# A change to a kernel

A Trainium2 kernel in Tile for eight cores. Each change is traced through the code before it is run; then its result is given, and at the end why.

## The inputs

From the reference program:

~~~python
D_MODEL = 1024
BATCH = 1
SEQ = 512
DEPTH = 1
EPS = 1e-6
POOL_WINDOWS = (2, 4, 8, 16)
POOL_GROUPS = 4
POOL_WIDTH = D_MODEL // 2
POOL_GROUP_DIM = POOL_WIDTH // POOL_GROUPS
DN_HEADS = 8
DN_HEAD_DIM = 128
DN_WIDTH = DN_HEADS * DN_HEAD_DIM
CONV_WIDTH = 4
CHUNK = 64
PEER_HEADS = 8
N_KEYS = 128
N_EXPERTS = N_KEYS * N_KEYS
PEER_TOPK = 16
PEER_HALF = 128
PEER_QUERY_DIM = 2 * PEER_HALF
PEER_BLOCK = 64
SPLIT_POINTS = (
    POOL_WIDTH,
    POOL_WIDTH + 3 * DN_WIDTH,
    POOL_WIDTH + 4 * DN_WIDTH,
    POOL_WIDTH + 4 * DN_WIDTH + DN_HEADS,
    POOL_WIDTH + 4 * DN_WIDTH + 2 * DN_HEADS,
    POOL_WIDTH + 4 * DN_WIDTH + 2 * DN_HEADS + D_MODEL,
)
IN_COLS = POOL_WIDTH + 4 * DN_WIDTH + 2 * DN_HEADS + 2 * D_MODEL
kernel_name = "hybrid_pool_deltanet_peer_block"
_drawn_inputs = setup_float32
def setup_float32(seed: int = 0) -> dict:
    key = jax.random.key(0)
    ks = jax.random.split(key, 20)
    f32 = jnp.float32
    def nrm(k, shape, scale):
        return scale * jax.random.normal(k, shape, f32)
    def gain(k, shape):
        return 1.0 + 0.05 * jax.random.normal(k, shape, f32)
    dt = jnp.exp(jax.random.uniform(ks[7], (DEPTH, DN_HEADS), f32, math.log(1e-3), math.log(1e-1)))
    dt_bias = dt + jnp.log(-jnp.expm1(-dt))
    a_log = jnp.log(jax.random.uniform(ks[8], (DEPTH, DN_HEADS), f32, 1.0, 16.0))
    return {
        "x": jax.random.normal(ks[0], (BATCH, SEQ, D_MODEL), f32),
        "mix_norm_w": gain(ks[1], (DEPTH, D_MODEL)),
        "w_in": nrm(ks[2], (DEPTH, D_MODEL, IN_COLS), D_MODEL ** -0.5),
        "pool_w": nrm(ks[3], (DEPTH, POOL_GROUPS, POOL_GROUP_DIM, POOL_GROUP_DIM), POOL_GROUP_DIM ** -0.5),
        "pool_scale": 1.0 + 0.1 * jax.random.normal(ks[4], (DEPTH, POOL_WIDTH), f32),
        "conv_w": nrm(ks[5], (DEPTH, CONV_WIDTH, 3 * DN_WIDTH), CONV_WIDTH ** -0.5),
        "a_log": a_log,
        "dt_bias": dt_bias,
        "dn_norm_w": gain(ks[6], (DEPTH, DN_HEAD_DIM)),
        "w_pool_up": nrm(ks[9], (DEPTH, POOL_WIDTH, D_MODEL), POOL_WIDTH ** -0.5),
        "w_dn_up": nrm(ks[10], (DEPTH, DN_WIDTH, D_MODEL), DN_WIDTH ** -0.5),
        "w_mix_out": nrm(ks[11], (DEPTH, D_MODEL, D_MODEL), D_MODEL ** -0.5),
        "ffn_norm_w": gain(ks[12], (DEPTH, D_MODEL)),
        "peer_w_query": nrm(ks[13], (DEPTH, D_MODEL, PEER_HEADS * PEER_QUERY_DIM), D_MODEL ** -0.5),
        "peer_keys_1": nrm(ks[14], (DEPTH, PEER_HEADS, N_KEYS, PEER_HALF), PEER_HALF ** -0.5),
        "peer_keys_2": nrm(ks[15], (DEPTH, PEER_HEADS, N_KEYS, PEER_HALF), PEER_HALF ** -0.5),
        "peer_down": nrm(ks[16], (DEPTH, N_EXPERTS, D_MODEL), D_MODEL ** -0.5),
        "peer_up": nrm(ks[17], (DEPTH, N_EXPERTS, D_MODEL), PEER_HEADS ** -0.5),
        "final_norm_w": gain(ks[18], (D_MODEL,)),
    }
def setup_float32(seed=0):
    import zlib
    import numpy as np
    out = dict(_drawn_inputs(seed))
    spreads = {}
    factors = {}
    for name, (base, spread) in spreads.items():
        noise = np.random.default_rng([zlib.crc32(name.encode()), seed]).standard_normal(out[name].shape)
        drawn = base * np.exp(spread * noise) if base else spread * noise
        out[name] = __import__('jax').numpy.asarray(drawn.astype(out[name].dtype))
    for name, factor in factors.items():
        out[name] = (out[name] * factor).astype(out[name].dtype)
    return out
def setup_inputs():
    return {k: jnp.asarray(v).astype(jnp.bfloat16) for k, v in setup_float32(0).items()}
~~~

## The kernel

This version passes the check below. Parts that the changes do not touch are left out, as marked.

~~~python
from collections import deque
import ml_dtypes
import numpy as np
import concourse.bass as bass
import concourse.tile as tile
from concourse import mybir
from concourse.kernels.custom_comms.mesh import tile_mesh_einops_device
F32 = mybir.dt.float32
BF = mybir.dt.bfloat16
U32 = mybir.dt.uint32
ALU = mybir.AluOpType
ACT = mybir.ActivationFunctionType
AX = mybir.AxisListType
ET = mybir.EngineType
NC = 8
GROUPS = [list(range(NC))]
T = 512
D = 1024
TO = T // NC
EPS = 1e-6
NEG = -3.0e38
RECTS = ((0, 1, 16), (1, 1, 8), (2, 2, 5), (4, 4, 3), (8, 8, 1))
NCAND = sum(n * m for _, n, m in RECTS)
LEVELS = (2, 4, 8, 16, 32, 64, 128)
def input_shard_spec():
    return {}
def const_tables():
    i = np.arange(128)
    def bd(b):
        return (i[:, None] // b == i[None, :] // b).astype(np.float32)
    cb = [bd(b) - bd(b // 2) for b in LEVELS]
    triu = (i[:, None] <= i[None, :]).astype(np.float32)
# ... lines 33 to 43 left out
    pt = pt.transpose(0, 2, 1, 3).reshape(NC * 128, 384)
    return (pt.astype(ml_dtypes.bfloat16), np.concatenate(cb, 1).astype(ml_dtypes.bfloat16),
            np.concatenate(cf, 1).astype(np.float32), sel.astype(ml_dtypes.bfloat16))
def kernel(tc: tile.TileContext, ins: dict, outs: list) -> None:
    with tc.manual_schedule(engines={ET.PE, ET.Activation, ET.DVE}):
        body(tc, ins, outs)
def body(tc, ins, outs):
    nc = tc.nc
    out = outs[0][0]
    pid = nc.partition_id()
    V, S, G, PE = nc.vector, nc.scalar, nc.gpsimd, nc.tensor
    act = S.activation
# ... lines 56 to 59 left out
    t_sel = nc.inline_tensor(c_sel, name="c_sel")
    x_d = ins["x"][0]
    w_in = ins["w_in"][0].rearrange("(k p) n -> p k n", p=128)
    with tc.tile_pool(name="cst", bufs=1) as cst, \
         tc.tile_pool(name="ps", bufs=5, space=bass.MemoryType.PSUM) as psp, \
         tc.tile_pool(name="ps2", bufs=3, space=bass.MemoryType.PSUM) as psq:
        def pst(shape=(128, 512), dt=F32):
            return psp.tile(list(shape), dt, name="ps", tag="ps")
        s2 = tc.tile_pool(name="s2", bufs=1, side="right")
        s2p = s2.__enter__()
        e1_cm = tc.tile_pool(name="e1", bufs=1, side="right")
        e1 = e1_cm.__enter__()
        sw = tc.tile_pool(name="sw", bufs=1, side="right")
        swp = sw.__enter__()
        ep_cm = tc.tile_pool(name="ep", bufs=1)
        ep = ep_cm.__enter__()
        ident = cst.tile([128, 128], BF, name="ident")
        ones_b = cst.tile([128, 512], BF, name="ones_b")
        ones_m = ones_b[:, 0:128]
        V.memset(ones_b[:], 1.0)
        rows = e1.tile([8, 128], BF, name="rows")
        rowc = e1.tile([12, 128], BF, name="rowc")
        rows2 = e1.tile([21, 128], BF, name="rows2")
        x_sb = e1.tile([128, 4, D], BF, name="x_sb", tag="x_sb")
        wh = {key: e1.tile([128, 8, n], BF, name="wh", tag=f"wh{key}")
              for key, n in (("K", 128), ("V", 128), ("Q", 128), ("Z", 128), ("0", 128), ("1", 128), ("P", 66))}
        adt = ep.tile([128, 2], BF, name="adt")
        S.dma_start(out=rows[:], in_=ins["mix_norm_w"][0].rearrange("(k p) -> k p", p=128))
        W2, WF, PSC, DNW = 0, 8, 16, 20
        for i in range(4):
            nc.sync.dma_start(out=x_sb[:, i, :], in_=x_d[i * 128:(i + 1) * 128, :])
        with tc.manual_schedule(engines={ET.Pool}):
            G.memset(ident[:], 1.0)
            G.affine_select(out=ident[:], in_=ident[:], compare_op=ALU.is_equal, fill=0.0,
                            base=0, pattern=[[-1, 128]], channel_multiplier=1)
            G.dma_start(out=adt[:, 0:1], in_=ins["a_log"][0:1, bass.ds(pid, 1)].partition_broadcast(128))
            G.dma_start(out=adt[:, 1:2], in_=ins["dt_bias"][0:1, bass.ds(pid, 1)].partition_broadcast(128))
            for j in range(3):
                G.dma_start(out=rowc[4 * j:4 * j + 4, :],
                            in_=ins["conv_w"][0][:, bass.ds(pid * 128 + 1024 * j, 128)])
            Pz = ep.tile([128, 7, 4, 64], F32, name="Pz")
            G.memset(Pz[:].rearrange("p a b c -> p (a b c)"), 0.0)
        S.preload_act_table_set("natural_log_exp_and_others")
        HB = 512
        def ldw(key, c, o=0, n=128):
            nc.sync.dma_start(out=wh[key][:, :, o:o + n], in_=w_in[:, :, bass.ds(c, n)])
        ldw("P", pid * 64, 0, 64)
        ldw("P", pid + HB + 4096, 64, 1)
        ldw("P", pid + HB + 4104, 65, 1)
        ldw("K", pid * 128 + HB + 1024)
        cf = ep.tile([128, 2, 128], F32, name="cf")
        nc.sync.dma_start(out=cf[:].rearrange("p a b -> p (a b)"), in_=t_f[:, :])
        triu_f, nu = cf[:, 0, :], cf[:, 1, :]
        ldw("Q", pid * 128 + HB)
        mk = ep.tile([128, 7, 128], BF, name="mk")
        nc.sync.dma_start(out=mk[:].rearrange("p a b -> p (a b)"), in_=t_mk[:, :])
        ldw("V", pid * 128 + HB + 2048)
        ldw("Z", pid * 128 + HB + 3072)
        for j in range(2):
            ldw(str(j), pid * 128 + HB + 4112 + 1024 * j)
        ptab = ep.tile([128, 3, 128], BF, name="ptab")
        nc.sync.dma_start(out=ptab[:].rearrange("p a b -> p (a b)"), in_=t_pt[bass.ds(pid * 128, 128), :])
        G.dma_start(out=rows2[W2:W2 + 8, :], in_=ins["ffn_norm_w"][0].rearrange("(k p) -> k p", p=128))
        G.dma_start(out=rows2[WF:WF + 8, :], in_=ins["final_norm_w"].rearrange("(k p) -> k p", p=128))
        G.dma_start(out=rows2[PSC:PSC + 4, :], in_=ins["pool_scale"][0].rearrange("(k p) -> k p", p=128))
        G.dma_start(out=rows2[DNW:DNW + 1, :], in_=ins["dn_norm_w"][0:1, :])
        downT = cst.tile([128, 8, 16, 128], BF, name="downT")
        hT = cst.tile([128, 8, TO], F32, name="hT")
        x2 = cst.tile([128, 8, 8, TO], BF, name="x2")
        xn2 = cst.tile([128, 8, TO], BF, name="xn2")
        eps_t = cst.tile([128, 1], F32, name="eps_t")
        epq = cst.tile([128, 1], F32, name="epq")
        e16 = cst.tile([128, 1], F32, name="e16")
        wq = cst.tile([128, 8, 256], BF, name="wq")
        keysT = cst.tile([128, 2, 128], BF, name="keysT")
        sel = cst.tile([128, TO], BF, name="sel")
# ... lines 136 to 138 left out
        TT = [ep.tile([128, 384], BF, name=f"TT{n}") for n in range(4)]
        Tm = [t_[:, 0:128] for t_ in TT]
        Tt = [t_[:, 128:256] for t_ in TT]
        dnup = swp.tile([128, 8, D], BF, name="dnup")
        plup = swp.tile([128, 4, D], BF, name="plup")
        plw = swp.tile([64, 8, 128], BF, name="plw")
        mixw = swp.tile([128, 8, D], BF, name="mixw")
        xo = s2p.tile([TO, D], BF, name="xo")
        kst = s2p.tile([128, 2, 128], BF, name="kst")
        dn_d = ins["peer_down"][0].rearrange("(a b) d -> a b d", b=128)
        dsts = {}
        def load_dn(q4, ap):
            nc.sync.dma_start(out=ap, in_=dn_d[:, bass.ds(pid * 16 + q4, 1), :].rearrange("a b d -> a (b d)"))
            dsts[q4] = ap
        def load_early():
            nc.sync.dma_start(out=dnup[:], in_=ins["w_dn_up"][0].rearrange("(k p) n -> p k n", p=128))
            nc.sync.dma_start(out=mixw[:], in_=ins["w_mix_out"][0].rearrange("(k p) n -> p k n", p=128))
            xa = e1.tile([128, 4, D], BF, name="xa", tag="x_sb")
            for q4 in range(4):
                load_dn(q4, xa[:, q4, :])
            nc.sync.dma_start(out=wq[:], in_=ins["peer_w_query"][0].rearrange("(k p) n -> p k n", p=128)[:, :, bass.ds(pid * 256, 256)])
        def load_wh():
            for q4, key in enumerate("KQVZ01"):
                t_ = e1.tile([128, 8, 128], BF, name="xw", tag=f"wh{key}")
                load_dn(4 + q4, t_[:].rearrange("p k c -> p (k c)"))
        nc.sync.dma_start(out=plup[:], in_=ins["w_pool_up"][0].rearrange("(k p) n -> p k n", p=128))
        nc.sync.dma_start(out=plw[:], in_=ins["pool_w"][0].rearrange("g (h p) d -> p (g h) d", p=64))
        nc.sync.dma_start(out=xo[:], in_=x_d[bass.ds(pid * TO, TO), :])
        nc.sync.dma_start(out=kst[:, 0:1, :], in_=ins["peer_keys_1"][0].rearrange("h k c -> k h c")[:, bass.ds(pid, 1), :])
        nc.sync.dma_start(out=kst[:, 1:2, :], in_=ins["peer_keys_2"][0].rearrange("h k c -> k h c")[:, bass.ds(pid, 1), :])
        nc.sync.dma_start(out=sel[:], in_=t_sel[bass.ds(pid * 128, 128), :])
        pend = deque()
        nxt_unit = [0]
        def bg(n, engs="VA", pool="q", lag=1):
            for u in range(n):
# ... lines 174 to 177 left out
                if pool == "q":
                    p = psq.tile([128, 4, 128], BF, name="psd", tag="psd")
                else:
                    p = pst([128, 4, 128], BF)
                for k in range(4):
                    kk = 4 * hh + k
                    PE.transpose(p[:, k, :], dst[:, kk * 128:(kk + 1) * 128], ident[:])
                def evac(e, p=p, q4=q4, hh=hh):
                    (V.tensor_copy if e == "V" else S.copy)(downT[:, 4 * hh:4 * hh + 4, q4, :], p[:])
                pend.append((evac, engs[nxt_unit[0] % len(engs)]))
                nxt_unit[0] += 1
                while len(pend) > lag:
                    f, e = pend.popleft()
                    f(e)
        def bg_flush():
            while pend:
                f, e = pend.popleft()
                f(e)
        def warm(n):
            for _ in range(n):
                p = psq.tile([128, 512], F32, name="psd", tag="psd")
                PE.matmul(p[:], ones_m, ones_b[:], start=True, stop=True)
        vecs = e1.tile([128, 8], F32, name="vecs")
        vecc = e1.tile([128, 12], F32, name="vecc")
        vec2 = cst.tile([128, 21], F32, name="vec2")
        ss1 = e1.tile([128, 4], F32, name="ss1")
        rs1 = e1.tile([128, 4], F32, name="rs1")
        mh = ep.tile([128, 4], F32, name="mh")
        V.memset(mh[:], -0.5)
        xT = e1.tile([128, 8, T], BF, name="xT")
        pre = e1.tile([128, 3, T + 4], BF, name="pre")
        V.memset(pre[:, :, 0:4], 0.0)
        bin1 = ep.tile([128, 8, 3, TO], BF, name="bin1")
        bout1 = s2p.tile([128, 8, 3, TO], BF, name="bout1")
        V.memset(bin1[64:128, :, 2, :], 0.0)
        def ssq(i, a):
            junk = e1.tile([128, D], BF, name="junk", tag="scr", bufs=2)
            if a:
                act(junk[:], x_sb[:, i, :], ACT.Square, accum_out=ss1[:, i:i + 1])
            else:
                V.scalar_tensor_tensor(junk[:], x_sb[:, i, :], 1.0, x_sb[:, i, :], ALU.mult, ALU.mult,
                                       accum_out=ss1[:, i:i + 1])
        xb = {}
        def xtr(i):
            half, i2 = divmod(i, 2)
            for kk in range(2):
                if i2 == 0:
                    xb[half, kk] = pst([128, 4, 256], BF)
                for k in range(4):
                    PE.transpose(xb[half, kk][:, k, i2 * 128:(i2 + 1) * 128],
                                 x_sb[:, i, (4 * kk + k) * 128:(4 * kk + k + 1) * 128], ident[:])
        def xevac(half, engs="VAVAVAVA"):
            for e, kx in zip(engs, (0, 4, 1, 5, 2, 6, 3, 7)):
                dst = xT[:, kx, half * 256:(half + 1) * 256]
                src = xb[half, kx // 4][:, kx % 4, :]
                if e == "V":
                    V.tensor_scalar(dst, src, vecs[:, kx:kx + 1], None, ALU.mult)
                else:
                    act(dst, src, ACT.Copy, scale=vecs[:, kx:kx + 1])
        def rows_t(src, n, dst):
            p = psq.tile([128, n], BF, name="psd", tag="psd")
            PE.transpose(p[:], src[:], ident[:n, :n])
            V.tensor_copy(dst[:], p[:])
        warm(4)
        xtr(0)
        for n in range(4):
            V.tensor_copy(TT[n][:, 0:256].rearrange("p (a c) -> p a c", a=2), ident[:].unsqueeze(1).to_broadcast([128, 2, 128]))
        ssq(0, False)
        ssq(1, True)
        warm(1)
        rows_t(rows, 8, vecs)
        xtr(1)
        xevac(0)
        warm(1)
        xtr(2)
        warm(1)
        xtr(3)
        xevac(1, "VAVAVAVV")
        ssq(2, False)
        ssq(3, True)
        rows_t(rowc, 12, vecc)
        act(rs1[:], ss1[:], ACT.Ln, scale=1.0 / D, bias=eps_t[:])
        act(rs1[:], rs1[:], ACT.Exp, scale=-0.5)
        diag = e1.tile([128, 12, 128], BF, name="diag")
        def build_diag(j, eng):
            eng.tensor_tensor(diag[:, 4 * j:4 * j + 4, :], ident[:].unsqueeze(1).to_broadcast([128, 4, 128]),
                              vecc[:, 4 * j:4 * j + 4].unsqueeze(2).to_broadcast([128, 4, 128]), ALU.mult)
        build_diag(1, G)
        build_diag(0, G)
        build_diag(2, G)
        load_early()
        bag = {}
        pba = pst([128, 4, 66])
        def pba_mm(n):
            for k in range(8):
                PE.matmul(pba[:, n, :], xT[:, k, n * 128:(n + 1) * 128], wh["P"][:, k, :], start=k == 0, stop=k == 7)
        def proj_items(key, wkey, pool=None):
            def one(k):
                if k == 0:
                    bag[key] = pst([128, T]) if pool else psq.tile([128, T], F32, name="psd", tag="psd")
                PE.matmul(bag[key][:], wh[wkey][:, k, :], xT[:, k, :], start=k == 0, stop=k == 7)
            return [lambda k=k: one(k) for k in range(8)]
        def conv_items(key, j, pool=None):
            def one(t):
                if t == 0:
                    bag[key] = pst([128, T]) if pool else psq.tile([128, T], F32, name="psd", tag="psd")
                PE.matmul(bag[key][:], diag[:, 4 * j + t, :], pre[:, j, 1 + t:1 + t + T], start=t == 0, stop=t == 3)
            return [lambda t=t: one(t) for t in range(4)]
        def run(fs):
            for f in fs:
                f()
        warm(2)
        pba_mm(0)
        pba_mm(1)
        warm(2)
        pba_mm(2)
        pba_mm(3)
        adf = ep.tile([128, 2], F32, name="adf")
        ba = ep.tile([128, 4, 2], F32, name="ba")
        plT = ep.tile([128, 4, 64], BF, name="plT")
        beta = ep.tile([128, 4], F32, name="beta")
        al = ep.tile([128, 4], F32, name="al")
        ab = ep.tile([128, 4], F32, name="ab")
        gg = ep.tile([128, 4], F32, name="gg")
        ea = ep.tile([128, 1], F32, name="ea")
        rs1b = e1.tile([128, 4, 128], BF, name="rs1b")
        rs1c = e1.tile([128, 4, 128], BF, name="rs1c")
        rs1e = e1.tile([128, 4], F32, name="rs1e")
        V.tensor_copy(rs1b[:], rs1[:].unsqueeze(2).to_broadcast([128, 4, 128]))
        V.tensor_tensor(rs1e[:], rs1[:], rs1b[:, :, 0], ALU.subtract)
        V.tensor_copy(rs1c[:], rs1e[:].unsqueeze(2).to_broadcast([128, 4, 128]))
        V.tensor_copy(adf[:], adt[:])
        V.tensor_tensor(ba[:], pba[:, :, 64:66], rs1[:].unsqueeze(2).to_broadcast([128, 4, 2]), ALU.mult)
        V.tensor_scalar(al[:], ba[:, :, 1], adf[:, 1:2], None, ALU.add)
        V.scalar_tensor_tensor(ab[:], al[:], -1.0, al[:], ALU.mult, ALU.min)
        run(proj_items("k", "K", 1))
# ... lines 314 to 320 left out
        rsb = e1.tile([128, T], F32, name="rsb")
        act(rsb[:], prs[:], ACT.Copy)
        act(ea[:], adf[:, 0:1], ACT.Exp)
        act(ab[:], ab[:], ACT.Exp)
# ... lines 325 to 327 left out
        def evac_pre(j, p):
            V.tensor_tensor(pre[:, j, 4:], p[:], rsb[:], ALU.mult)
        def f2(name):
            return ep.tile([128, T], F32, name=name, tag="f2", bufs=4)
        def tanh_half(p):
            th = f2("th")
            act(th[:], p[:], ACT.Tanh, scale=0.5)
            return th
        QT = ep.tile([128, T], BF, name="QT")
        KT = ep.tile([128, T], BF, name="KT")
        VT = ep.tile([128, T], BF, name="VT")
        evac_pre(1, bag["k"])
        V.scalar_tensor_tensor(gg[:], al[:], 0.0, ab[:], ALU.max, ALU.add)
        V.tensor_scalar(gg[:], gg[:], ea[:], -1.0, ALU.mult, ALU.mult)
        gbc = f2("gbc")
        V.tensor_copy(gbc[:].rearrange("p (n c) -> p n c", n=4), gg[:].unsqueeze(2).to_broadcast([128, 4, 128]))
        V.tensor_tensor(plT[:], pba[:, :, 0:64], rs1[:].unsqueeze(2).to_broadcast([128, 4, 64]), ALU.mult)
        V.tensor_scalar(beta[:], beta[:], 1.0, None, ALU.add)
        V.reciprocal(beta[:], beta[:])
        run(conv_items("ck", 1, 1))
# ... lines 348 to 351 left out
        pgc = psq.tile([128, 4], F32, name="psd", tag="psd")
# ... lines 353 to 356 left out
        ngc = ep.tile([128, 4], F32, name="ngc")
# ... lines 358 to 360 left out
        Eb = ep.tile([128, T], BF, name="Eb")
        for n in range(4):
            c = slice(n * 128, (n + 1) * 128)
            V.scalar_tensor_tensor(Eu[:, c], pgb[:, c], ngc[:, n:n + 1], nu, ALU.add, ALU.min)
        V.scalar_tensor_tensor(KT[:], thk[:], 1.0, pck[:], ALU.add, ALU.mult)
        act(Eb[:], Eu[:], ACT.Exp)
        egc = ep.tile([128, T], BF, name="egc")
        glast = ep.tile([128, 4], F32, name="glast")
        sqk = ep.tile([128, T], BF, name="sqk", tag="sq", bufs=2)
        act(sqk[:], KT[:], ACT.Square)
        pkk = pst()
        for n in range(4):
            c = slice(n * 128, (n + 1) * 128)
            PE.matmul(pkk[:, c], KT[:, c], KT[:, c], start=True, stop=True)
        run(vi[4:8])
# ... lines 376 to 378 left out
        def m4(a):
            return a.unsqueeze(1).to_broadcast([128, 4, 128])
        def v4(a):
            return a.rearrange("p (n c) -> p n c", c=128)
        Lt = ep.tile([128, T], BF, name="Lt")
        Lof = ep.tile([128, 7, T], BF, name="Lof")
        V.tensor_tensor(Lt[:], pkk[:], Eb[:], ALU.mult)
        ksum = ep.tile([128, 4], F32, name="ksum")
        r2k = ep.tile([128, 4], F32, name="r2k")
        nb2 = ep.tile([128, 4], F32, name="nb2")
        rk = ep.tile([128, 4], F32, name="rk")
        vsc = ep.tile([128, 4], F32, name="vsc")
        def lof(eng, li):
            eng.tensor_tensor(v4(Lof[:, li, :]), v4(Lt[:]), m4(mk[:, li, :]), ALU.mult)
# ... lines 393 to 395 left out
        act(egc[:], pgb[:], ACT.Exp)
        V.tensor_scalar(ksum[:], pks[:], 4.0 * EPS, None, ALU.add)
        V.reciprocal(r2k[:], ksum[:])
        V.scalar_tensor_tensor(nb2[:], r2k[:], -1.0, beta[:], ALU.mult, ALU.mult)
        V.tensor_copy(glast[:], pgb[:].rearrange("p (n c) -> p n c", c=128)[:, :, 127])
        G.tensor_tensor(rk[:], ksum[:], mh[:], ALU.pow)
        work = deque()
        def pe_item(f):
            work.append((True, f))
        def x_item(f):
            work.append((False, f))
        def fill(n):
            while work and (n > 0 or not work[0][0]):
                is_pe, f = work.popleft()
                f()
                n -= is_pe
        Pb = Pz[:].rearrange("p a b c -> p (a b c)").bitcast(BF).rearrange("p (a b c) -> p a b c", a=7, b=4)
        bank = {}
        def half(a, par, w):
            return a.rearrange("p (g two w) -> p g two w", two=2, w=w)[:, :, par, :]
        def both(n, w):
            a = TT[n][:, 0:2 * (128 + w)].rearrange("p (a c) -> p a c", a=2)[:, :, 0:128]
            return a.rearrange("p a (g two w) -> p a g two w", two=2, w=w)[:, :, :, 0, :]
        def first(li, pair):
            w, last = LEVELS[li] // 2, li == len(LEVELS) - 1
            for n in pair:
                bank[n] = pst([128, 256])
                PE.matmul(bank[n][:, 0:64], Lof[:, li, n * 128:(n + 1) * 128], half(Tm[n], 0, w), start=True, stop=True)
            for n in pair:
                dst = half(Pb[:, li, n, :], 0, w)
                src = bank[n][:, 0:64].rearrange("p (g w) -> p g w", w=w)
                if n < 2:
                    V.tensor_scalar(dst, src, nb2[:, n:n + 1], None, ALU.mult)
                else:
                    act(dst, src, ACT.Copy, scale=nb2[:, n:n + 1])
        def second(li, pair):
            w, last = LEVELS[li] // 2, li == len(LEVELS) - 1
            for n in pair:
                Pn = Pb[:, li, n, :]
                o = [bank[n][:, 128 + 64 * x:192 + 64 * x] for x in range(2)]
                for x in range(1 if last else 0, 2):
                    if n >= 2:
                        PE.matmul(o[x], ident[:], half((Tm, Tt)[x][n], x, w), start=True, stop=False)
                    if x == 0:
                        PE.matmul(o[0], Tt[n], half(Pn, 0, w), start=n < 2, stop=True)
                    else:
                        PE.matmul(o[1], Pn, half(Tt[n], 1, w), start=n < 2, stop=True)
            for n in pair:
                if last:
                    dst = half(Tt[n], 1, w)
                    src = bank[n][:, 192:256].rearrange("p (g w) -> p g w", w=w)
                else:
                    dst = both(n, w)
                    src = bank[n][:, 128:256].rearrange("p (a g w) -> p a g w", a=2, w=w)
                if n < 2:
                    V.tensor_tensor(dst, src, dst, ALU.add)
                else:
                    act(dst, src, ACT.Copy)
        QD = ep.tile([128, T], BF, name="QD")
        At = ep.tile([128, T], BF, name="At")
        Kd = ep.tile([128, T], BF, name="Kd")
        Kb = ep.tile([128, T], BF, name="Kb")
        Vb = ep.tile([128, T], BF, name="Vb")
        kd = ep.tile([128, 4], F32, name="kd")
        be = ep.tile([128, 4], F32, name="be")
        egl = ep.tile([128, 4], F32, name="egl")
        sqq = ep.tile([128, T], BF, name="sqq", tag="sq", bufs=2)
        zz = ep.tile([128, T], BF, name="zz")
        og = ep.tile([128, T], BF, name="og")
        xoT = s2p.tile([128, 8, TO], BF, name="xoT")
        def f_small():
            act(be[:], ngc[:], ACT.Exp, scale=-1.0)
            act(egl[:], glast[:], ACT.Exp)
            V.tensor_tensor(be[:], be[:], nb2[:], ALU.mult)
            V.tensor_tensor(kd[:], glast[:], ngc[:], ALU.add)
            act(kd[:], kd[:], ACT.Exp)
        def psq_tr(key, src, dt=BF):
            bag[key] = p = psq.tile([128, T], dt, name="psd", tag="psd")
            for n in range(4):
                c = slice(n * 128, (n + 1) * 128)
                PE.transpose(p[:, c], src[:, c], ident[:])
        def f_q3():
            V.scalar_tensor_tensor(QT[:], bag["thq"][:], 1.0, bag["q2"][:], ALU.add, ALU.mult)
            G.tensor_tensor(QD[:], QT[:], egc[:], ALU.mult)
            G.tensor_scalar(sqq[:], QT[:], 128.0 * 128.0 * EPS, 0.0, ALU.mult, ALU.add)
            G.tensor_tensor(sqq[:], sqq[:], QT[:], ALU.mult)
        def f_v3():
            V.scalar_tensor_tensor(VT[:], bag["thv"][:], 1.0, bag["cv"][:], ALU.add, ALU.mult)
            V.scalar_tensor_tensor(vsc[:], rk[:], 0.5, beta[:], ALU.mult, ALU.mult)
        def f_vt2(n):
            c = slice(n * 128, (n + 1) * 128)
            act(Vb[:, c], bag["vt"][:, c], ACT.Copy, scale=vsc[:, n:n + 1])
        def f_kt2(n):
            c = slice(n * 128, (n + 1) * 128)
            if n:
                act(Kb[:, c], bag["kt"][:, c], ACT.Copy, scale=be[:, n:n + 1])
            if n < 3:
                act(Kd[:, c], bag["kt"][:, c], ACT.Copy, scale=kd[:, n:n + 1])
        def f_at():
            bag["at"] = p = psq.tile([128, T], F32, name="psd", tag="psd")
            for n in range(4):
                c = slice(n * 128, (n + 1) * 128)
                PE.matmul(p[:, c], KT[:, c], QT[:, c], start=True, stop=True)
        def f_at2():
            V.tensor_tensor(At[:], bag["at"][:], Eb[:], ALU.mult)
        def f_vecs():
            p = psq.tile([128, 21], BF, name="psd", tag="psd")
            PE.transpose(p[:], rows2[:], ident[:21, :21])
            V.tensor_copy(vec2[:], p[:])
            V.tensor_scalar(vec2[:, DNW:DNW + 1], vec2[:, DNW:DNW + 1], 0.5, None, ALU.mult)
        def raw(key):
            t_ = f2("f2t")
            V.tensor_tensor(t_[:], bag[key][:], rsb[:], ALU.mult)
            bag[key + "f"] = t_
        def f_gate(j):
            act(bin1[:, :, j, :], bag[f"g{j}f"][:].rearrange("p (s t) -> p s t", s=8), ACT.Tanh, scale=0.5)
        def f_pool():
            bag["pool"] = p = psq.tile([64, T], F32, name="psd", tag="psd")
            for n in range(4):
                c = slice(n * 128, (n + 1) * 128)
                PE.matmul(p[:, c], plT[:, n, :], ptab[:, min(n, 1), :], start=True, stop=n == 0)
                if n:
                    PE.matmul(p[:, c], plT[:, n - 1, :], ptab[:, 2, :], start=False, stop=True)
        def f_xo():
            pxo = psq.tile([128, 8, TO], BF, name="psd", tag="psd")
            for k in range(8):
                PE.transpose(pxo[:, k, :], xo[:, k * 128:(k + 1) * 128], ident[:TO, :TO])
            V.tensor_copy(xoT[:], pxo[:])
        def f_keys():
            pkt = psq.tile([128, 2, 128], BF, name="psd", tag="psd")
            for half_ in range(2):
                PE.transpose(pkt[:, half_, :], kst[:, half_, :], ident[:])
            S.copy(keysT[:], pkt[:])
        def seq(pes, xs):
            xs = dict(xs)
            for i, f in enumerate(pes):
                pe_item(f)
                if i in xs:
                    x_item(xs[i])
        def later(f, *a):
            return lambda: f(*a)
        work.extend((True, f) for f in [lambda: psq_tr("kt", KT)])
        x_item(f_small)
        seq(conv_items("q2", 0), {1: later(f_kt2, 0), 2: later(f_kt2, 1)})
        x_item(lambda: bag.update(thq=tanh_half(bag["q2"])))
        x_item(lambda: evac_pre(2, bag["v"]))
        seq(proj_items("z", "Z"), {0: later(f_kt2, 2), 2: f_q3, 3: later(f_kt2, 3)})
        seq(conv_items("cv", 2), {})
        x_item(lambda: bag.update(thv=tanh_half(bag["cv"])))
        x_item(later(raw, "z"))
        pe_item(f_at)
        pe_item(f_pool)
        x_item(f_v3)
        x_item(lambda: bag.update(thz=tanh_half_s(bag["zf"])))
        pe_item(lambda: psq_tr("vt", VT))
        x_item(lambda: S.copy(bin1[0:64, :, 2, :], bag["pool"][:].rearrange("p (s t) -> p s t", s=8)))
        x_item(f_at2)
        pe_item(f_vecs)
        for n in range(4):
            x_item(later(f_vt2, n))
        x_item(lambda: V.scalar_tensor_tensor(zz[:], bag["thz"][:], 1.0, bag["zf"][:], ALU.add, ALU.mult))
        seq(proj_items("g0", "0"), {})
        seq(proj_items("g1", "1"), {1: later(raw, "g0"), 2: later(f_gate, 0)})
        x_item(later(raw, "g1"))
        x_item(later(f_gate, 1))
        pe_item(f_xo)
        pe_item(f_keys)
        def tanh_half_s(t_):
            th = f2("thz")
            act(th[:], t_[:], ACT.Tanh, scale=0.5)
            return th
        PA, PB = (0, 2), (1, 3)
        for li in range(len(LEVELS)):
# ... lines 569 to 573 left out
            if li == 0:
                evac_pre(0, bag["q"])
            fill(2 if li else 1)
            second(li, PA)
            first(li, PB)
            fill(2)
        second(len(LEVELS) - 1, PB)
        Wt = [None] * 4
        for n in range(1, 4):
            c = slice(n * 128, (n + 1) * 128)
            pw = pst([128, 128])
            PE.matmul(pw[:], Kb[:, c], Tt[n], start=True, stop=True)
            t_ = ep.tile([128, 128], BF, name="Wt", tag=f"Wt{n}")
            act(t_[:], pw[:], ACT.Copy)
            Wt[n] = t_
        St = ep.tile([128, 128], F32, name="St")
        Sb = None
        oS = ep.tile([128, 3 * 128], F32, name="oS")
        osq = ep.tile([128, T], BF, name="osq", tag="sq2", bufs=1)
        rob = ep.tile([128, T], BF, name="rob", tag="sq3", bufs=1)
        def pv_start(n):
            p = pst([128, 128])
            PE.matmul(p[:], Tt[n], Vb[:, n * 128:(n + 1) * 128], start=True, stop=n == 0)
            return p
        def onorm(c, po, part):
            if part == 0:
                bag["pn"] = pn = psq.tile([128, T], F32, name="psd", tag="psd")
                PE.matmul(pn[:, c], ones_m, sqq[:, c], start=True, stop=False)
                PE.matmul(pn[:, c], ones_m, osq[:, c], start=False, stop=True)
                return
            ro = f2("ro")
            act(ro[:, c], bag["pn"][:, c], ACT.Ln, scale=1.0 / 128, bias=epq[:])
            act(rob[:, c], ro[:, c], ACT.Exp, scale=-0.5)
            V.scalar_tensor_tensor(rob[:, c], rob[:, c], vec2[:, DNW:DNW + 1], zz[:, c], ALU.mult, ALU.mult)
            V.tensor_tensor(og[:, c], po, rob[:, c], ALU.mult)
        def left():
            return len([1 for w_ in work if w_[0]])
        while work and (left() > 14 or not work[0][0]):
            fill(1)
        pvn = pv_start(0)
        for n in range(4):
            c = slice(n * 128, (n + 1) * 128)
            po = pst([128, 128])
            if n:
                PE.matmul(pvn[:], Wt[n][:], Sb[:], start=False, stop=True)
                PE.matmul(po[:], Sb[:], QD[:, c], start=True, stop=False)
            vn = ep.tile([128, 128], BF, name="vn", tag="vn", bufs=2)
            V.tensor_copy(vn[:], pvn[:])
            if n < 3:
                pvn = pv_start(n + 1)
            if n == 3:
                onorm(slice(0, 384), oS[:], 0)
            else:
                fill(2)
            if n < 3:
                pkv = pst([128, 128])
                PE.matmul(pkv[:], Kd[:, c], vn[:], start=True, stop=True)
            PE.matmul(po[:], vn[:], At[:, c], start=n == 0, stop=True)
            if n < 3:
                Sn = ep.tile([128, 128], BF, name="Sb", tag="Sb2", bufs=2)
                if n == 0:
                    V.tensor_copy(Sn[:], pkv[:])
                    S.copy(St[:], pkv[:])
                else:
                    V.scalar_tensor_tensor(Sn[:], St[:], egl[:, n:n + 1], pkv[:], ALU.mult, ALU.add)
                    V.scalar_tensor_tensor(St[:], St[:], egl[:, n:n + 1], pkv[:], ALU.mult, ALU.add)
                Sb = Sn
                act(osq[:, c], po[:], ACT.Square)
                act(oS[:, c], po[:], ACT.Copy)
                fill(100 if n == 2 else 4)
                if n == 2:
                    S.preload_act_table_set("natural_log_exp_and_others")
                    tile_mesh_einops_device(tc, bout1[:].rearrange("p s j t -> p s (j t)"),
                                            bin1[:].rearrange("p s j t -> p (s j t)"),
                                            rearrange="R p (S c) -> S p R c", replica_groups=GROUPS)
        onorm(slice(0, 384), oS[:], 1)
        act(osq[:, 384:], po[:], ACT.Square)
        load_wh()
        onorm(slice(384, 512), po[:], 0)
        ypT = s2p.tile([128, 4, TO], BF, name="ypT")
        pyp = pst([128, 4, TO])
        for g in range(4):
            for h in range(2):
                PE.matmul(pyp[:, g, :], plw[:, 2 * g + h, :], bout1[0:64, 2 * g + h, 2, :], start=h == 0, stop=h == 1)
        onorm(slice(384, 512), po[:], 1)
        V.tensor_tensor(ypT[:], pyp[:], vec2[:, PSC:PSC + 4].unsqueeze(2).to_broadcast([128, 4, TO]), ALU.mult)
        oT = s2p.tile([128, 8, TO], BF, name="oT")
        tile_mesh_einops_device(tc, oT[:], og[:], rearrange="R p (S c) -> S p R c", replica_groups=GROUPS)
        ep_cm.__exit__(None, None, None)
        late_cm = tc.tile_pool(name="late", bufs=1, reuse_waits="tile")
        lp = late_cm.__enter__()
        aT = lp.tile([128, 16, 4, 8, TO // 4], BF, name="aT")
        grs = [lp.tile([128, 8, 16, TO // 4], BF, name=f"gr{i}") for i in range(4)]
        def h4(a, h):
            return a[:, 4 * h:4 * h + 4]
        for q4 in range(10, 16):
            ap = grs[(q4 - 10) // 2][:].rearrange("p r j t -> p (r j t)")[:, (q4 % 2) * D:(q4 % 2) * D + D]
# ... lines 671 to 676 left out
        ya = s2p.tile([128, 8, TO], F32, name="ya", tag="sf", bufs=2)
        V.scalar_tensor_tensor(ya[:], bout1[:, :, 0, :], 1.0, pya[:], ALU.add, ALU.mult)
        yb = s2p.tile([128, 8, TO], F32, name="yb", tag="sf", bufs=2)
        mg = s2p.tile([128, 8, TO], BF, name="mg")
        for h in range(2):
            pyb = pst([128, 4, TO])
            for m in range(4 * h, 4 * h + 4):
                for k in range(8):
                    PE.matmul(pyb[:, m - 4 * h, :], dnup[:, k, m * 128:(m + 1) * 128], oT[:, k, :], start=k == 0, stop=k == 7)
            V.scalar_tensor_tensor(h4(yb, h), h4(bout1, h)[:, :, 1, :], 1.0, pyb[:], ALU.add, ALU.mult)
            V.tensor_tensor(h4(mg, h), h4(yb, h), h4(ya, h), ALU.add)
        hsq = s2p.tile([128, 8, TO], BF, name="hsq")
        hw = s2p.tile([128, 8, TO], F32, name="hw", tag="sf", bufs=2)
        for h in range(2):
            ph = pst([128, 4, TO])
            for m in range(4 * h, 4 * h + 4):
                for k in range(8):
                    PE.matmul(ph[:, m - 4 * h, :], mixw[:, k, m * 128:(m + 1) * 128], mg[:, k, :], start=k == 0, stop=k == 7)
            V.scalar_tensor_tensor(h4(hT, h), ph[:], 0.5, h4(xoT, h), ALU.mult, ALU.add)
            act(h4(hsq, h), h4(hT, h), ACT.Square)
            V.tensor_tensor(h4(hw, h), h4(hT, h), vec2[:, W2 + 4 * h:W2 + 4 * h + 4].unsqueeze(2).to_broadcast([128, 4, TO]), ALU.mult)
        bg(2, "AV", "p")
        pss = pst([128, TO])
        for k in range(8):
            PE.matmul(pss[:], ones_m, hsq[:, k, :], start=k == 0, stop=k == 7)
        r2 = s2p.tile([128, TO], F32, name="r2")
# ... lines 703 to 710 left out
        rt_cm = tc.tile_pool(name="rt", bufs=1, reuse_waits="tile")
        lt = rt_cm.__enter__()
        up_d = ins["peer_up"][0].rearrange("(a b) d -> a b d", b=128)
        iok = lt.tile([128, 128], U32, name="iok")
        G.iota(iok[:], pattern=[[1, 128]], base=0, channel_multiplier=0)
        iorep = lt.tile([128, 128, 16], BF, name="iorep")
        G.iota(iorep[:], pattern=[[1, 128], [0, 16]], base=0, channel_multiplier=0, allow_small_or_imprecise_dtypes=True)
        qT = lt.tile([128, 2, T], BF, name="qT")
        for half in range(2):
# ... lines 720 to 723 left out
            if half:
                V.tensor_copy(qT[:, half, :], src)
            else:
                S.copy(qT[:, half, :], src)
        NP = 4
        PT = TO // NP
        dj = [0]
        def down(n=1):
            for _ in range(n):
                j = dj[0]
                if j >= 16:
                    return
                dj[0] += 1
                p = pst([128, 8, TO])
                for k in range(8):
                    PE.matmul(p[:], downT[:, k, j, :], x2[:, :, k, :], start=k == 0, stop=k == 7)
                act(aT[:, j].rearrange("p n r t -> p r n t"), p[:].rearrange("p r (n t) -> p r n t", n=NP), ACT.Gelu)
# ... lines 741 to 743 left out
        ub_cm = tc.tile_pool(name="ub", bufs=1, side="right", reuse_waits="tile")
        ub = ub_cm.__enter__()
        upw = ub.tile([128, 16, D], BF, name="upw")
        for q4 in range(4):
            V.memset(upw[0:1, 4 * q4, 0:2], 0.0)
            nc.sync.dma_start(out=upw[:, 4 * q4:4 * q4 + 4, :], in_=up_d[:, bass.ds(pid * 16 + 4 * q4, 4), :])
        down()
        psc = [pst([128, 4, 128]), pst([128, 4, 128])]
# ... lines 752 to 754 left out
        s_emb = lt.tile([128, 2, 4, 128], U32, name="s_emb")
# ... lines 756 to 758 left out
        v16 = lt.tile([128, 2, 4, 16], F32, name="v16")
        tmp = lt.tile([128, 2, 4, 128], F32, name="tmp")
# ... lines 761 to 768 left out
        ib = lt.tile([128, 2, 4, 16], U32, name="ib")
        vm = lt.tile([128, 2, 4, 16], F32, name="vm")
# ... lines 771 to 776 left out
        cand = lt.tile([128, 4, NCAND], F32, name="cand")
        cidx = lt.tile([128, 4, NCAND], U32, name="cidx")
        off = 0
        for k0, n, m in RECTS:
            def rect(a):
                return a[:, :, off:off + n * m].rearrange("p h (a b) -> p h a b", b=m)
            def fst(a):
                return a[:, 0, :, k0:k0 + n].unsqueeze(3).to_broadcast([128, 4, n, m])
            def snd(a):
                return a[:, 1, :, 0:m].unsqueeze(2).to_broadcast([128, 4, n, m])
# ... lines 787 to 791 left out
        w16 = lt.tile([128, 4, 16], F32, name="w16")
# ... lines 793 to 799 left out
        scu = lt.tile([128, 4, 16], U32, name="scu")
        V.tensor_scalar(scu[:], wu, 0xFFFFC000, 0, ALU.bitwise_and, ALU.bitwise_or)
        ii = lt.tile([128, 2, 4, 16], U32, name="ii")
        V.tensor_scalar(ii[:, 0], wu, 7, 127, ALU.logical_shift_right, ALU.bitwise_and)
        V.tensor_scalar(ii[:, 1], wu, 127, 0, ALU.bitwise_and, ALU.bitwise_or)
        r3 = lt.tile([128, 3, 4, 16], BF, name="r3")
        V.tensor_copy(r3[:, 0:2], ii[:])
        ex = lt.tile([128, 4, 16], F32, name="ex")
        zs = lt.tile([128, 4], F32, name="zs")
# ... lines 809 to 814 left out
        r3d = lt.tile([128, 8, 3, 16], BF, name="r3d")
        for b in range(2):
            V.tensor_copy(r3d[:, b::2], r3[:].rearrange("p a n k -> p n a k"))
        land = lt.tile([128, 8, 3, 16], BF, name="land")
# ... lines 819 to 821 left out
        landc = lt.tile([128, 3, 8, 16], BF, name="landc")
# ... lines 823 to 826 left out
        rT = lt.tile([128, 3, TO], BF, name="rT")
        V.tensor_copy(rT[:], p3[:])
        gr = []
        def mulA(pc, js):
            for j in js:
                V.tensor_tensor(aT[:, j, pc], aT[:, j, pc], gr[pc][:, :, j, :], ALU.mult)
        hots = {}
        def onehots(pc):
            ts = slice(pc * PT, (pc + 1) * PT)
            o1 = lt.tile([128, 128, PT], BF, name="o1", tag="o1", bufs=2)
            o2 = lt.tile([128, 128, PT], BF, name="o2", tag="o2", bufs=2)
            def bc(a):
                return rT[:, a, ts].unsqueeze(1).to_broadcast([128, 128, PT])
            V.tensor_tensor(o1[:], iorep[:], bc(0), ALU.is_equal)
            V.tensor_tensor(o2[:], iorep[:], bc(1), ALU.is_equal)
            V.tensor_tensor(o2[:], o2[:], bc(2), ALU.mult)
            hots[pc] = (o1, o2)
        def gate_piece(pc):
            o1, o2 = hots[pc]
            gs = lt.tile([128, 128, PT], BF, name="gs", tag="gs", bufs=2)
            for t0 in range(0, PT, 4):
                p = psq.tile([128, 4, 128], F32, name="psd", tag="psd")
                for t in range(4):
                    PE.matmul(p[:, t, :], o1[:, :, t0 + t], o2[:, :, t0 + t], start=True, stop=True)
                S.copy(gs[:, :, t0:t0 + 4].rearrange("p i t -> p t i"), p[:])
            tile_mesh_einops_device(tc, grs[pc][:].rearrange("p r j t -> p r (j t)"),
                                    gs[:].rearrange("p i t -> p (i t)"),
                                    rearrange="R p (S c) -> S p R c", replica_groups=GROUPS)
            gr.append(grs[pc])
# ... lines 856 to 877 left out
        l2_cm = tc.tile_pool(name="l2", bufs=1, reuse_waits="tile")
        l2 = l2_cm.__enter__()
        hf = l2.tile([128, 8, TO], F32, name="hf")
        hfw = l2.tile([128, 8, TO], F32, name="hfw")
        class Part:
            pass
        def part_new(p0, p1, tag, gs):
            q = Part()
            q.p0, q.p1, q.n, q.tp = p0, p1, p1 - p0, (p1 - p0) * PT
            q.t = slice(p0 * PT, p1 * PT)
            q.gs = gs
            q.ys = [l2.tile([128, 8, gs, q.tp], BF, name=f"ys{tag}{g}") for g in range(8 // gs)]
            q.yr = [l2.tile([128, 8, gs, q.tp], BF, name=f"yr{tag}{g}") for g in range(8 // gs)]
            q.tag = tag
            return q
        def up(q, m):
            p = pst([128, q.n, 8, PT])
            for j in range(16):
                PE.matmul(p[:], upw[:, j, m * 128:(m + 1) * 128], aT[:, j, q.p0:q.p1], start=j == 0, stop=j == 15)
            src = p[:].rearrange("p n r t -> p r n t")
            dst = q.ys[m // q.gs][:, :, m % q.gs, :].rearrange("p r (n t) -> p r n t", n=q.n)
            if m % 2:
                V.tensor_copy(dst, src)
            else:
                S.copy(dst, src)
        def send(q, g):
            tile_mesh_einops_device(tc, q.yr[g][:].rearrange("p r m t -> p r (m t)"),
                                    q.ys[g][:].rearrange("p s m t -> p (s m t)"),
                                    rearrange="R p (S c) -> S p R c", replica_groups=GROUPS)
        def reduce(q, g):
            gs = q.gs
            p = pst([128, gs, q.tp])
            for r in range(8):
                PE.matmul(p[:], ident[:], q.yr[g][:, r], start=r == 0, stop=r == 7)
            ms = slice(gs * g, gs * g + gs)
            V.tensor_tensor(hf[:, ms, q.t], p[:], hT[:, ms, q.t], ALU.add)
            if g == 0:
                q.fsq = l2.tile([128, 8, q.tp], BF, name=f"fsq{q.tag}")
            act(q.fsq[:, ms], hf[:, ms, q.t], ACT.Square)
            V.tensor_tensor(hfw[:, ms, q.t], hf[:, ms, q.t],
                            vec2[:, WF + gs * g:WF + gs * g + gs].unsqueeze(2).to_broadcast([128, gs, q.tp]), ALU.mult)
        def norm(q):
            pf = pst([128, q.tp])
            for k in range(8):
                PE.matmul(pf[:], ones_m, q.fsq[:, k, :], start=k == 0, stop=k == 7)
            rf = l2.tile([128, q.tp], F32, name=f"rf{q.tag}")
            act(rf[:], pf[:], ACT.Ln, scale=1.0 / D, bias=eps_t[:])
            act(rf[:], rf[:], ACT.Exp, scale=-0.5)
            q.of = l2.tile([128, 8, q.tp], BF, name=f"of{q.tag}")
            V.tensor_tensor(q.of[:], hfw[:, :, q.t], rf[:].unsqueeze(1).to_broadcast([128, 8, q.tp]), ALU.mult)
        def finish_part(q):
            pof = [pst([q.tp, 4, 128], BF) for _ in range(2)]
            for k in range(8):
                PE.transpose(pof[k // 4][:, k % 4, :], q.of[:, k, :], ident[:])
            oo = l2.tile([q.tp, D], BF, name=f"oo{q.tag}")
            V.tensor_copy(oo[:, 0:512], pof[0][:].rearrange("p k d -> p (k d)"))
            S.copy(oo[:, 512:], pof[1][:].rearrange("p k d -> p (k d)"))
            q.oall = oall = l2.tile([q.tp, 8, D], BF, name=f"oall{q.tag}")
            tile_mesh_einops_device(tc, oall[:], oo[:], repeat="R p c -> S p R c", replica_groups=GROUPS)
        def store(q, eng):
            eng.dma_start(out=out.rearrange("(r p) d -> p r d", p=TO)[q.t], in_=q.oall[:])
        A = part_new(0, 3, "a", 4)
        B = part_new(3, 4, "b", 8)
# ... lines 941 to 971 left out
~~~

## The check

Each version is built for the chip and then run in the instruction-level simulator with its race detector on. The run must end, and the outputs must be finite and agree with the reference within bounds. A version can fail by a data race, a semaphore race, a deadlock, NaN or inf, wrong values, a read of memory that it has not written, or a refusal by the build. The simulator fills memory that was never written with NaN and refuses most reads of bytes that still belong to an earlier tile. Tile gives a tile its slot at its first write; tiles of one tag take their slots in the order in which the code first writes them, while other ready work may be reordered; a deadlock over slots is found when the kernel is built.

## Change 1, to the kernel above

~~~diff
--- before.py
+++ after.py
@@ -85,6 +85,8 @@
               for key, n in (("K", 128), ("V", 128), ("Q", 128), ("Z", 128), ("0", 128), ("1", 128), ("P", 66))}
         adt = ep.tile([128, 2], BF, name="adt")
         S.dma_start(out=rows[:], in_=ins["mix_norm_w"][0].rearrange("(k p) -> k p", p=128))
+        for j in range(3):
+            S.dma_start(out=rowc[4 * j:4 * j + 4, :], in_=ins["conv_w"][0][:, bass.ds(pid * 128 + 1024 * j, 128)])
         W2, WF, PSC, DNW = 0, 8, 16, 20
         for i in range(4):
             nc.sync.dma_start(out=x_sb[:, i, :], in_=x_d[i * 128:(i + 1) * 128, :])
@@ -94,9 +96,6 @@
                             base=0, pattern=[[-1, 128]], channel_multiplier=1)
             G.dma_start(out=adt[:, 0:1], in_=ins["a_log"][0:1, bass.ds(pid, 1)].partition_broadcast(128))
             G.dma_start(out=adt[:, 1:2], in_=ins["dt_bias"][0:1, bass.ds(pid, 1)].partition_broadcast(128))
-            for j in range(3):
-                G.dma_start(out=rowc[4 * j:4 * j + 4, :],
-                            in_=ins["conv_w"][0][:, bass.ds(pid * 128 + 1024 * j, 128)])
             Pz = ep.tile([128, 7, 4, 64], F32, name="Pz")
             G.memset(Pz[:].rearrange("p a b c -> p (a b c)"), 0.0)
         S.preload_act_table_set("natural_log_exp_and_others")
@@ -250,21 +249,16 @@
         xevac(0)
         warm(1)
         xtr(2)
-        warm(1)
         xtr(3)
         xevac(1, "VAVAVAVV")
         ssq(2, False)
         ssq(3, True)
-        rows_t(rowc, 12, vecc)
         act(rs1[:], ss1[:], ACT.Ln, scale=1.0 / D, bias=eps_t[:])
         act(rs1[:], rs1[:], ACT.Exp, scale=-0.5)
         diag = e1.tile([128, 12, 128], BF, name="diag")
         def build_diag(j, eng):
             eng.tensor_tensor(diag[:, 4 * j:4 * j + 4, :], ident[:].unsqueeze(1).to_broadcast([128, 4, 128]),
                               vecc[:, 4 * j:4 * j + 4].unsqueeze(2).to_broadcast([128, 4, 128]), ALU.mult)
-        build_diag(1, G)
-        build_diag(0, G)
-        build_diag(2, G)
         load_early()
         bag = {}
         pba = pst([128, 4, 66])
@@ -286,10 +280,10 @@
         def run(fs):
             for f in fs:
                 f()
-        warm(2)
+        warm(3)
         pba_mm(0)
         pba_mm(1)
-        warm(2)
+        warm(4)
         pba_mm(2)
         pba_mm(3)
         adf = ep.tile([128, 2], F32, name="adf")
@@ -306,6 +300,10 @@
         V.tensor_copy(rs1b[:], rs1[:].unsqueeze(2).to_broadcast([128, 4, 128]))
         V.tensor_tensor(rs1e[:], rs1[:], rs1b[:, :, 0], ALU.subtract)
         V.tensor_copy(rs1c[:], rs1e[:].unsqueeze(2).to_broadcast([128, 4, 128]))
+        rows_t(rowc, 12, vecc)
+        build_diag(1, G)
+        build_diag(0, G)
+        build_diag(2, G)
         V.tensor_copy(adf[:], adt[:])
         V.tensor_tensor(ba[:], pba[:, :, 64:66], rs1[:].unsqueeze(2).to_broadcast([128, 4, 2]), ALU.mult)
         V.tensor_scalar(al[:], ba[:, :, 1], adf[:, 1:2], None, ALU.add)
@@ -554,6 +552,7 @@
         for n in range(4):
             x_item(later(f_vt2, n))
         x_item(lambda: V.scalar_tensor_tensor(zz[:], bag["thz"][:], 1.0, bag["zf"][:], ALU.add, ALU.mult))
+        x_item(lambda: G.tensor_scalar(zz[:], zz[:], vec2[:, DNW:DNW + 1], 0.0, ALU.mult, ALU.add))
         seq(proj_items("g0", "0"), {})
         seq(proj_items("g1", "1"), {1: later(raw, "g0"), 2: later(f_gate, 0)})
         x_item(later(raw, "g1"))
@@ -576,7 +575,7 @@
             fill(2 if li else 1)
             second(li, PA)
             first(li, PB)
-            fill(2)
+            fill(1)
         second(len(LEVELS) - 1, PB)
         Wt = [None] * 4
         for n in range(1, 4):
@@ -588,14 +587,14 @@
             Wt[n] = t_
         St = ep.tile([128, 128], F32, name="St")
         Sb = None
-        oS = ep.tile([128, 3 * 128], F32, name="oS")
+        oS = ep.tile([128, T], F32, name="oS")
         osq = ep.tile([128, T], BF, name="osq", tag="sq2", bufs=1)
         rob = ep.tile([128, T], BF, name="rob", tag="sq3", bufs=1)
         def pv_start(n):
             p = pst([128, 128])
             PE.matmul(p[:], Tt[n], Vb[:, n * 128:(n + 1) * 128], start=True, stop=n == 0)
             return p
-        def onorm(c, po, part):
+        def onorm(c, part):
             if part == 0:
                 bag["pn"] = pn = psq.tile([128, T], F32, name="psd", tag="psd")
                 PE.matmul(pn[:, c], ones_m, sqq[:, c], start=True, stop=False)
@@ -604,12 +603,9 @@
             ro = f2("ro")
             act(ro[:, c], bag["pn"][:, c], ACT.Ln, scale=1.0 / 128, bias=epq[:])
             act(rob[:, c], ro[:, c], ACT.Exp, scale=-0.5)
-            V.scalar_tensor_tensor(rob[:, c], rob[:, c], vec2[:, DNW:DNW + 1], zz[:, c], ALU.mult, ALU.mult)
-            V.tensor_tensor(og[:, c], po, rob[:, c], ALU.mult)
+            V.tensor_tensor(og[:, c], oS[:, c], rob[:, c], ALU.mult)
         def left():
             return len([1 for w_ in work if w_[0]])
-        while work and (left() > 14 or not work[0][0]):
-            fill(1)
         pvn = pv_start(0)
         for n in range(4):
             c = slice(n * 128, (n + 1) * 128)
@@ -621,10 +617,9 @@
             V.tensor_copy(vn[:], pvn[:])
             if n < 3:
                 pvn = pv_start(n + 1)
+            fill(2)
             if n == 3:
-                onorm(slice(0, 384), oS[:], 0)
-            else:
-                fill(2)
+                onorm(slice(0, 384), 0)
             if n < 3:
                 pkv = pst([128, 128])
                 PE.matmul(pkv[:], Kd[:, c], vn[:], start=True, stop=True)
@@ -639,23 +634,24 @@
                     V.scalar_tensor_tensor(St[:], St[:], egl[:, n:n + 1], pkv[:], ALU.mult, ALU.add)
                 Sb = Sn
                 act(osq[:, c], po[:], ACT.Square)
-                act(oS[:, c], po[:], ACT.Copy)
-                fill(100 if n == 2 else 4)
-                if n == 2:
+                V.tensor_tensor(oS[:, c], po[:], zz[:, c], ALU.mult)
+                fill((3, 100, 0)[n])
+                if n == 1:
                     S.preload_act_table_set("natural_log_exp_and_others")
                     tile_mesh_einops_device(tc, bout1[:].rearrange("p s j t -> p s (j t)"),
                                             bin1[:].rearrange("p s j t -> p (s j t)"),
                                             rearrange="R p (S c) -> S p R c", replica_groups=GROUPS)
-        onorm(slice(0, 384), oS[:], 1)
         act(osq[:, 384:], po[:], ACT.Square)
+        V.tensor_tensor(oS[:, 384:], po[:], zz[:, 384:], ALU.mult)
+        onorm(slice(0, 384), 1)
         load_wh()
-        onorm(slice(384, 512), po[:], 0)
+        onorm(slice(384, 512), 0)
+        onorm(slice(384, 512), 1)
         ypT = s2p.tile([128, 4, TO], BF, name="ypT")
         pyp = pst([128, 4, TO])
         for g in range(4):
             for h in range(2):
                 PE.matmul(pyp[:, g, :], plw[:, 2 * g + h, :], bout1[0:64, 2 * g + h, 2, :], start=h == 0, stop=h == 1)
-        onorm(slice(384, 512), po[:], 1)
         V.tensor_tensor(ypT[:], pyp[:], vec2[:, PSC:PSC + 4].unsqueeze(2).to_broadcast([128, 4, TO]), ALU.mult)
         oT = s2p.tile([128, 8, TO], BF, name="oT")
         tile_mesh_einops_device(tc, oT[:], og[:], rearrange="R p (S c) -> S p R c", replica_groups=GROUPS)
~~~

### Trace

1. Hunks in order.
 - `rowc` loads move from the Pool queue to the Activation queue.
 - One `warm(1)` goes. `rows_t(rowc, 12, vecc)` and the three `build_diag` calls move behind the `rs1c` copy. Warm counts become 3 and 4 (tag `psd`).
 - A new queue item scales `zz` in place on Pool by `vec2[:, DNW]`.
 - The level loop's last `fill(2)` becomes `fill(1)`.
 - `oS` grows from 384 to 512 columns of F32, 512 bytes more per partition.
 - `onorm` loses `po` and reads `oS`, which now holds `po * zz`.
 - The `while work and (left() > 14 ...)` loop is removed.
 - In the chunk loop, `fill(2)` runs for every n, the later fill is `(3, 100, 0)[n]`, and the first mesh exchange moves from n == 2 to n == 1.
 - Both `onorm` parts for the last chunk now come before `pyp`.

2. `rowc`: three DMAs fill rows 0-3, 4-7 and 8-11, all 12 partitions of the `[12, 128]` tile, before `rows_t(rowc, 12, vecc)`. The Trainium skill's DMA page says that only the full completion count means the data landed; Tile generates that wait from the tile dependency. Plain copies without a cast are legal on the Activation queue. The move closes.

3. `vecc` and `diag`: is either read before its write? `rows_t` writes `vecc`, then `build_diag(1, G)` reads `vecc[:, 4:8]`, and the first printed conv reader is `run(conv_items("ck", 1, 1))`, further down. `diag` is already allocated above. The Pool operands `ident`, `vecc` and `diag` are all in SBUF, so the GPSIMD ban on PSUM is respected.

4. `psd` has three slots. Each warm tile is written by one matmul and never read, so it releases after that matmul. The moved `rows_t` tile is read by the very next Vector copy. With warm(3), pba 0-1, warm(4), pba 2-3, the ring holds nothing that needs a later instruction in order to release, and `pba` lies in the other pool. No cycle appears.

5. `zz` on Pool: `G.tensor_scalar(zz[:], zz[:], vec2[:, DNW:DNW + 1], 0.0, ...)`. `f_vecs` writes `vec2` and halves column DNW, and it stands earlier in the queue. Input, output and scalar are in SBUF, and each core works on its own partitions. Algebraically the old result `po * ((rob * dnw) * zz)` becomes `(po * (zz * dnw)) * rob`. Only bf16 rounding moves, so the values hold, given that queue order places `zz` before its readers.

6. That last proviso needs a count. `fill(n)` runs n PE items, plus all non-PE items up to the next PE item. The PE items in queue order are:
 - 1 `kt`; 2-5 `q2`; 6-13 `z`; 14-17 `cv`; 18 `f_at`; 19 `f_pool`; 20 `vt`; 21 `f_vecs`; 22-29 `g0`; 30-37 `g1`; 38 `f_xo`; 39 `f_keys`.
 - After item 21 come the four `f_vt2` (the writers of `Vb`), the write of `zz`, and the new Pool scaling.

7. Printed fills in the level loop, before the change: li = 0 gives 1 + 2 = 3, and li = 1..6 give 2 + 2 = 4 each, so 27 in all. Then 12 PE items remain, and the old chunk loop's 2 + 4 + 2 + 4 consumes exactly 12 over n = 0 and 1. The old `while` would also have ensured at most 14 left, that is, at least 25 done, which is past item 21.

8. After the change: li = 0 gives 1 + 1 = 2; li = 1 gives 2 + 1, total 5; li = 3 reaches 11; li = 6 reaches 2 + 6 * 3 = 20. Item 20 is `vt`. The trailing items run too: the `bin1` copy and `f_at2`. The queue then stops in front of `pe_item(f_vecs)`. The `while`, which would have gone on to 25, is gone.

9. Which reader comes next? The `Wt` loop reads `Kb` for n = 1..3. `f_kt2(3)` follows PE item 9, so `Kb` is complete. Next is `pvn = pv_start(0)`, which issues `PE.matmul(p[:], Tt[n], Vb[:, n * 128:(n + 1) * 128], ...)` and reads `Vb[:, 0:128]`. The only printed writer is `f_vt2`: `act(Vb[:, c], bag["vt"][:, c], ACT.Copy, ...)`, still in the queue behind item 21. The first chunk-loop `fill(2)` would run it, but that stands after `pv_start(0)` and after `V.tensor_copy(vn[:], pvn[:])`. The program therefore reads `Vb` before any write of it, by a single PE item.

10. Could the lines left out change the count? Lines 569 to 573, at the top of the level loop, are not printed; one extra `fill(1)` there, even at a single level, would reach item 21. They must at least hold `first(li, PA)` and the pair-B `second` of the previous level, since neither is printed elsewhere inside the loop. The exact match of 12 remaining items in step 7 speaks for no hidden fill, but does not prove it.

11. The remaining consumers, briefly. `At` is written by `f_at2` after item 20, before its reader. `zz` is first read at n = 0 after `fill(2)`, which reaches item 22 and so covers both `zz` writes. At n = 1, `fill(2)` then `fill(100)` empty the queue, so every `bin1` slice is written before the mesh exchange. `f_xo` and `f_keys` are also done by then.

12. `onorm` after the change: part 0 for columns 0-383 at n = 3 reads `sqq` and `osq`, written for n = 0..2. Part 1 consumes that `pn` before part 0 for 384-511 replaces `bag["pn"]`. `oS[:, 384:]` is written before the last part 1. Each `oS` multiply has one PSUM input (`po`) and one SBUF input (`zz`), within the Vector engine's limit of one PSUM tensor. `og` is fully written before its exchange.

13. Weighing: the DMA move, the algebra, `psd` and the exchange move close by the lines quoted. The printed fills stop at item 20 while `Vb` needs item 21 before `pv_start(0)`. If the unseen lines hold no fill, the first failure is a read of `Vb` before anything has written it, on every schedule, because trace order itself puts the read first. A build refusal or a NaN is a less likely label for the same fault. The forecast is a read of unwritten memory, with a real chance of passing left by the omitted lines.

Verdict before the run: it reads memory that it has not written, or goes out of bounds (chance of passing: 36 in 100).

### Result

The version read memory that it had not written, or went out of bounds.

~~~text
concourse.bass_interp.WorkerFailure: Worker process crashed during simulation: 1 (exit code 1), 2 (exit code 1), 3 (exit code 1), 4 (exit code 1), 5 (exit code 1), 6 (exit code 1), 7 (exit code 1), 8 (exit code 1)
Worker 1 raised RuntimeError: Attempt to read data for sbuf tensor Vb_494 (id: 94) accessed memory that's uninitialized
(The other workers' errors are in this exception's `raised`, and on stderr.)
~~~

## Trying a fix

Steps 8 and 9 found it: the message's `Vb` is the tile that `pv_start(0)` reads after 20 PE items, with every `f_vt2` still queued behind item 21. The repair must run item 21 and its trailing items before that read; `fill(1)` there does exactly that.

~~~diff
--- before.py
+++ after.py
@@ -607,4 +607,5 @@
         def left():
             return len([1 for w_ in work if w_[0]])
+        fill(1)
         pvn = pv_start(0)
         for n in range(4):
~~~

`fill(1)` runs `f_vecs`, then all four `f_vt2` and both `zz` writes, and stops before item 22. The chunk loop then reaches items 23, 26 and 28, and `fill(100)` empties the queue before the first exchange at n == 1, so `bin1` is complete. The `vt` slot of `psd` is released before `g0` starts. What remains open is a fault that the early stop hid, such as the Pool scaling of `zz` or the earlier exchange; neither shows one in the printed lines. Chance of passing: 86 in 100.

The patched version passed the check.

The run confirms that the read of `Vb` was the only fault this check met; the patched version was not run on a chip. The patch cures the fault: item 21 and the `f_vt2` calls now come before the read. It gives up having the chunk loop's first `fill(2)` run those entries, and brings both `zz` writes forward as well. Restoring `fill(2)` at a single level would also reach 21. No run tested a hunk alone.

## Why change 1 failed

The rule, from the code and the message: a tile must be written in program order before its read. In the passing kernel the larger level-loop fills brought the queue past the writers, the draining `while` would have done so on its own, and the change took away both. A chip would be harmed (not run): the matmul would take stale bytes from SBUF.

The trace in hindsight. The forecast was right. Steps 7 to 9 decided it, and their counts hold.

Step 12 has one false phrase: `sqq` and `osq`, "written for n = 0..2". Only `osq` is written per chunk; `sqq` is written whole, 512 columns, by `f_q3` from the queue. Its conclusion stands.

Steps 8 and 10 rested on the unprinted head of the level loop. The result settles that doubt: those lines brought no fill that reaches item 21. No second fault was named, and the patched version showed none.

To carry over. When a change lowers `fill` counts or drops a draining loop in a hand-filled work queue, recount which queue item writes each tile and whether the items run before its first printed reader reach that item.
